# A change to a kernel

A Trainium2 kernel in raw Bass. Each change is traced through the code before it is run; then its result is given, and at the end why.

## The inputs

From the reference program:

~~~python
D_MODEL = 2048
BATCH = 1
SEQ = 256
DEPTH = 1
RMS_EPS = 1e-6
ATTN_HEADS = 16
ATTN_HEAD_DIM = 128
Q_LORA = 512
KV_LORA = 256
IDX_HEADS = 16
IDX_DIM = 64
INDEX_TOPK = 256
Q_BLOCK = 128
SSM_EXPAND = 2
SSM_INNER = SSM_EXPAND * D_MODEL
SSM_HEAD_DIM = 64
SSM_HEADS = SSM_INNER // SSM_HEAD_DIM
SSM_GROUPS = 8
SSM_HEADS_PER_GROUP = SSM_HEADS // SSM_GROUPS
SSM_STATE = 128
SSM_CONV = 4
SSM_CONV_DIM = SSM_INNER + 2 * SSM_GROUPS * SSM_STATE
SSM_CHUNK = 256
PEER_HEADS = 8
PEER_NKEYS = 128
PEER_EXPERTS = PEER_NKEYS * PEER_NKEYS
PEER_KEY_DIM = 128
PEER_TOPK = 16
PEER_BLOCK = 128
IN_WIDTHS = (Q_LORA, KV_LORA, IDX_DIM, IDX_HEADS, SSM_INNER, SSM_CONV_DIM, SSM_HEADS, D_MODEL, D_MODEL)
IN_WIDTH = sum(IN_WIDTHS)
IN_OFFSETS = tuple(int(o) for o in np.cumsum(IN_WIDTHS)[:-1])
kernel_name = "hybrid_dsa_mamba2_peer_block"
_drawn_inputs = setup_inputs
def setup_inputs(seed: int = 0) -> dict:
    key = jax.random.key(seed)
    ks = jax.random.split(key, 26)
    L = DEPTH
    f32 = jnp.float32
    def nrm(k, shape, fan_in):
        return jax.random.normal(k, shape, f32) * (fan_in ** -0.5)
    def gain(k, n):
        return 1.0 + 0.02 * jax.random.normal(k, (L, n), f32)
    dt0 = jnp.exp(jax.random.uniform(ks[13], (L, SSM_HEADS), f32, minval=float(np.log(1e-3)), maxval=float(np.log(1e-1))))
    return {
        "x": jax.random.normal(ks[0], (BATCH, SEQ, D_MODEL), f32),
        "g_norm1": gain(ks[1], D_MODEL),
        "w_in": nrm(ks[2], (L, D_MODEL, IN_WIDTH), D_MODEL),
        "g_cq": gain(ks[3], Q_LORA),
        "g_ckv": gain(ks[4], KV_LORA),
        "w_uq": nrm(ks[5], (L, Q_LORA, ATTN_HEADS * ATTN_HEAD_DIM), Q_LORA),
        "w_ukv": nrm(ks[6], (L, KV_LORA, ATTN_HEADS * 2 * ATTN_HEAD_DIM), KV_LORA),
        "g_qn": gain(ks[7], ATTN_HEAD_DIM),
        "g_kn": gain(ks[8], ATTN_HEAD_DIM),
        "w_iq": nrm(ks[9], (L, Q_LORA, IDX_HEADS * IDX_DIM), Q_LORA),
        "w_o_attn": nrm(ks[10], (L, ATTN_HEADS * ATTN_HEAD_DIM, D_MODEL), ATTN_HEADS * ATTN_HEAD_DIM),
        "conv_w": nrm(ks[11], (L, SSM_CONV, SSM_CONV_DIM), SSM_CONV),
        "conv_b": 0.02 * jax.random.normal(ks[12], (L, SSM_CONV_DIM), f32),
        "dt_bias": dt0 + jnp.log(-jnp.expm1(-dt0)),
        "a_log": jnp.log(jax.random.uniform(ks[14], (L, SSM_HEADS), f32, minval=1.0, maxval=16.0)),
        "d_skip": 1.0 + 0.1 * jax.random.normal(ks[15], (L, SSM_HEADS), f32),
        "g_ssm": gain(ks[16], SSM_INNER),
        "w_o_ssm": nrm(ks[17], (L, SSM_INNER, D_MODEL), SSM_INNER),
        "w_out": nrm(ks[18], (L, D_MODEL, D_MODEL), D_MODEL),
        "g_norm2": gain(ks[19], D_MODEL),
        "w_peer_q": nrm(ks[20], (L, D_MODEL, PEER_HEADS * 2 * PEER_KEY_DIM), D_MODEL),
        "peer_keys": nrm(ks[21], (L, PEER_HEADS, 2, PEER_NKEYS, PEER_KEY_DIM), PEER_KEY_DIM),
        "peer_u": nrm(ks[22], (L, PEER_EXPERTS, D_MODEL), D_MODEL),
        "peer_v": nrm(ks[23], (L, PEER_EXPERTS, D_MODEL), PEER_HEADS),
    }
def setup_inputs(seed=0):
    import zlib
    import numpy as np
    out = dict(_drawn_inputs(seed))
    spreads = {}
    factors = {'g_cq': 3.142,
     'g_ckv': 5.605,
     'g_qn': 6.281,
     'g_kn': 7.519,
     'g_ssm': 16.726,
     'conv_b': 3.958,
     'g_norm2': 7.468}
    for name, (base, spread) in spreads.items():
        noise = np.random.default_rng([zlib.crc32(name.encode()), seed]).standard_normal(out[name].shape)
        drawn = base * np.exp(spread * noise) if base else spread * noise
        out[name] = __import__('jax').numpy.asarray(drawn.astype(out[name].dtype))
    for name, factor in factors.items():
        out[name] = (out[name] * factor).astype(out[name].dtype)
    return out
~~~

## The kernel

This version passes the check below. Parts that the changes do not touch are left out, as marked.

~~~python
from contextlib import ExitStack
import concourse.bass as bass
from concourse import mybir
ALU = mybir.AluOpType
ACT = mybir.ActivationFunctionType
AX = mybir.AxisListType
F32 = mybir.dt.float32
F32R = mybir.dt.float32r
I32 = mybir.dt.int32
U32 = mybir.dt.uint32
P = 128
BANK = 512
PIECE_KC = 2
RING = 4
AHEAD = RING - 1
GATHERS = 8
EARLY = 4
NEG = -1.0e30
# ... lines 19 to 24 left out
        self.eng, self.sem, self.n, self.offset = eng, sem, 0, 0
    def mark(self, instruction):
        instruction.then_inc(self.sem, 1)
        self.n += 1
        return self.n
# ... lines 30 to 34 left out
    def enter(self, index, per_trip, first=0):
        self.n -= first * per_trip
        self.start, self.per = self.n, per_trip
# ... lines 38 to 41 left out
def hybrid_block(nc, x, g_norm1, w_in, g_cq, g_ckv, w_uq, w_ukv, g_qn, g_kn, w_iq, w_o_attn,
                 conv_w, conv_b, dt_bias, a_log, d_skip, g_ssm, w_o_ssm, w_out,
                 g_norm2, w_peer_q, peer_keys, peer_u, peer_v, out):
    T, D = x.shape[1], x.shape[2]
    NT = T // P
    KC = D // P
    QL, KVL = g_cq.shape[1], g_ckv.shape[1]
    HD = g_qn.shape[1]
    HEADS = w_uq.shape[2] // HD
    IDXH = 16
    IDXD = w_iq.shape[2] // IDXH
    TOPK = T // 4
    SH = dt_bias.shape[1]
    INNER = g_ssm.shape[1]
    SG = 8
    GH = SH // SG
    SHD = INNER // SH
    CONVD = conv_w.shape[2]
    CC = CONVD // P
    XC = INNER // P
# ... lines 62 to 66 left out
    c_cq = 0
    c_ckv = c_cq + QL
# ... lines 69 to 72 left out
    c_bc = c_xbc + INNER
    c_dt = c_xbc + CONVD
# ... lines 75 to 81 stand in the diff
    n_ya = n_attn + J * J_P
    n_ssm = n_ya + 4 * KP
    G_P = 4 * KP
    n_wout = n_ssm + SG * G_P
# ... lines 86 to 93 stand in the diff
        size = 4
        for s in shape[1:]:
            size *= s
        t = nc.alloc_sbuf_tensor_at(name, shape, dtype, offset=top[0])
        top[0] += (size + 31) // 32 * 32
# ... lines 99 to 108 stand in the diff
    iota_i = sb("iota_i", [P, PK], I32)
    COLS = 5 * CC + KC + XC + (QL + KVL) // P + 2 + KC
    columns = sb("columns", [P, COLS])
    steps_bc = sb("steps_bc", [P, 3, SH])
# ... lines 113 to 118 left out
    da_split = sb("da_split", [P, 4, SH], F32R)
# ... lines 120 to 122 left out
    w_raw = sb("w_raw", [P, RING, PIECE_KC, BANK])
# ... lines 124 to 132 left out
    cqt_hi = sb("cqt_hi", [P, QL // P, T], F32R)
    cqt_lo = sb("cqt_lo", [P, QL // P, T], F32R)
    ckvt_hi = sb("ckvt_hi", [P, KVL // P, T], F32R)
    ckvt_lo = sb("ckvt_lo", [P, KVL // P, T], F32R)
    r_qi = top[0]
    qi_t = sb("qi_t", [P, IDXH * IDXD // P, T])
    r_after_qi = top[0]
    ki_t = sb("ki_t", [P, T])
# ... lines 141 to 144 left out
    keep = sb("keep", [P, 3 * P])
# ... lines 146 to 165 left out
    cqn = sb("cqn", [P, NT, QL])
# ... lines 167 to 170 left out
    sp = sb("sp", [P, 8, NT * SH])
# ... lines 172 to 175 left out
    ya = sb("ya", [P, NT, D])
# ... lines 177 to 179 left out
    per_head_g = sb("per_head_g", [P, 5, GH])
    da_g = sb("da_g", [P, 4, GH], F32R)
    gain_g = sb("gain_g", [P, 4])
    mix_t = sb("mix_t", [P, GH, 3 * P])
# ... lines 184 to 235 left out
    with ExitStack() as ctx:
        def sem(name):
            return ctx.enter_context(nc.semaphore(name))
        acc = [ctx.enter_context(nc.psum_tensor(f"acc{i}", [P, 2, BANK], F32)) for i in "AB"]
        A, B = acc
        small = ctx.enter_context(nc.psum_tensor("small", [P, 2, BANK], F32))
        pair_d = ctx.enter_context(nc.psum_tensor("pair_d", [P, 2, BANK], F32))
        raw_landed = [sem(f"raw_landed{i}") for i in range(RING)]
# ... lines 244 to 246 left out
        acc_free_act = sem("acc_free_act")
        acc_free_dve = sem("acc_free_dve")
        small_full = sem("small_full")
        small_free_act = sem("small_free_act")
        small_free_dve = sem("small_free_dve")
# ... lines 252 to 255 left out
        consts = sem("consts")
# ... lines 257 to 259 left out
        pool_passed = sem("pool_passed")
# ... lines 261 to 278 left out
        probs = sem("probs")
        heads_full = sem("heads_full")
# ... lines 281 to 286 stand in the diff
        y_gated = sem("y_gated")
# ... lines 288 to 308 left out
        U_first = 9
# ... lines 310 to 312 left out
        J_AD = 3
        J_U, J_ACT, J_DVE = 12, 4, 8
        sf_act_j, sf_dve_j = IDXH, U_first + 4 + 1
        U_ssm = U_attn + J * J_U
        G_U, G_ACT, G_DVE = 12, 10, 2
        sf_act_g, sf_dve_g = sf_act_j + J * J_ACT, sf_dve_j + J * J_DVE
        U_late = U_ssm + SG * G_U
        sf_act_l, sf_dve_l = sf_act_g + SG * G_ACT, sf_dve_g + SG * G_DVE
        T_j = 8 + 3
        T_g = T_j + J * 2
        T_l = T_g + SG * 2
        af_dve_j, af_act_j = 3, 2
# ... lines 325 to 335 stand in the diff
        def gate_loads(trips, k):
# ... lines 337 to 339 left out
        class At:
            def __init__(self, k, index=0, per=0):
                self.k, self.index, self.per = k, index, per
            def plus(self, n):
                return At(self.k + n, self.index, self.per)
            def count(self, add=0):
# ... lines 346 to 351 stand in the diff
                    per += gate_loads(1, 0)
                elif self.k >= n_wout:
                    loads += gate_loads(SG, 0)
                return self.index * (per * 16) + loads * 16 if self.per else loads * 16
# ... lines 356 to 358 left out
        def done(eng, at):
            eng.wait_ge(w_used, at.count(1))
        block = ctx.enter_context(nc.Block())
        @block.sync
        def _(sp):
            for t in range(NT):
                sp.dma_start(x_sb[:, t, :], x[0, t * P:(t + 1) * P, :]).then_inc(x_landed[t], 16)
            def piece(n, local, w, row0, col0, width=BANK):
                slot = local % RING
                if not (isinstance(n, int) and n < RING):
                    sp.wait_ge(lo_split, n - RING + 1)
                src = w[0, bass.ds(row0, PIECE_KC * P), bass.ds(col0, width)]
                sp.dma_start(w_raw[:, slot, :, 0:width],
                             src.rearrange("(k p) n -> p k n", p=P)).then_inc(raw_landed[slot], 16)
            def full_block(n, local, w, col0, width=BANK):
                for j in range(KP):
                    piece(n + j, local + j, w, j * PIECE_KC * P, col0, width)
            def gate_block(n, local, g):
                for j in range(KP):
                    slot = (local + j) % RING
                    sp.wait_ge(lo_split, n + j - RING + 1)
                    half = BANK // 2
                    for b in range(2):
                        src = w_in[0, j * PIECE_KC * P:(j + 1) * PIECE_KC * P,
# ... lines 383 to 390 stand in the diff
                for j in range(2):
                    piece(n_idx + 2 * b + j, 2 * b + j, w_iq, j * PIECE_KC * P, b * BANK)
# ... lines 393 to 419 left out
        def _(pool):
            steps = Steps(pool, pool_step)
            def select(t, pattern, base, channel, fill):
                steps.wait()
                return pool.affine_select(out=t, in_=t, pattern=pattern, compare_op=ALU.is_ge, fill=fill,
                                          base=base, channel_multiplier=channel)
            steps.mark(pool.memset(ident[:, :], 0.0))
            steps.mark(pool.memset(tri[:, :], 1.0))
# ... lines 428 to 434 stand in the diff
                                          base=0, pattern=[[-1, P]], channel_multiplier=1))
            steps.mark(select(tri[:, :], [[1, P]], 0, -1, 0.0))
            for t in range(NT):
# ... lines 438 to 452 stand in the diff
                pool.wait_ge(acc_free_dve, j * J_AD + af_dve_j)
                pool.tensor_copy(conv_g[:, :, :], taps[:, :, bass.ds(j * 4 + XC, 4)]).then_inc(conv_g_ready, 1)
            pool.wait_ge(steps_landed, 48)
            pool.wait_ge(da_lo, 1)
            pool.wait_ge(small_free_dve, sf_dve_j)
# ... lines 458 to 463 left out
            with pool.Fori(0, SG) as g:
                pool.wait_ge(small_free_dve, g * G_DVE + sf_dve_g)
                pool.tensor_copy(conv_g[:, :, :], taps[:, :, bass.ds(g * 4, 4)]).then_inc(group_ready, 1)
                pool.tensor_copy(bc_g[:, :, :], bc_pairs[:, :, bass.ds(g, 1), :].rearrange("p k g t -> p k (g t)")).then_inc(group_ready, 1)
                pool.tensor_copy(per_head_g[:, :, :], per_head[:, :, bass.ds(g * GH, GH)]).then_inc(group_ready, 1)
# ... lines 469 to 474 stand in the diff
                                       x_tok[:, t, :].rearrange("p (h c) -> p h c", c=SHD),
                                       per_head_g[:, 4, :].unsqueeze(2).broadcast_to([P, GH, SHD]),
                                       ALU.mult).then_inc(skip_ready, 1)
                pool.wait_ge(acc_free_act, g * 2 + (af_act_g + 2))
# ... lines 479 to 519 left out
        def _(act):
# ... lines 521 to 527 left out
            def tick(at):
                if at.per or at.k + AHEAD < n_all:
                    split(at.plus(AHEAD))
            def full(u):
                act.wait_ge(small_full, u + 1)
            def turn_hi(u, bank, dst, gain, first):
                full(u)
                for i in range(2):
                    ins = act.activation(dst[:, first + i, :], small[:, bank, i * T:(i + 1) * T], ACT.Copy,
                                         scale=1.0 if gain is None else gain[:, first + i:first + i + 1])
                ins.then_inc(turned_hi, 1)
# ... lines 539 to 564 left out
            c_cqg = 5 * CC + KC + XC
            act.wait_ge(small_free_dve, 1)
            for r in range(2):
# ... lines 568 to 574 stand in the diff
                if n == KP - 1:
                    done(act, At(n))
# ... lines 577 to 603 stand in the diff
            for h in range(IDXH):
                full(U_idx + h)
                if h >= 2:
# ... lines 607 to 620 stand in the diff
                act.activation(q_raw[:, :, :, :].rearrange("p t h d -> p (t h d)"),
                               B[:, :, :].rearrange("p t n -> p (t n)"), ACT.Copy).then_inc(acc_free_act, 1)
# ... lines 623 to 649 left out
                for r in range(2):
                    act.wait_ge(heads_full, j * 2 + (r + 1))
                    act.activation(attn_hi[:, bass.ds(j * 4 + 2 * r, 2), :].rearrange("p h t -> p (h t)"),
                                   A[:, r, :], ACT.Copy).then_inc(turned_hi, 1)
                done(act, at(11))
                act.wait_ge(conv_g_ready, j + 1)
                for c in range(4):
# ... lines 657 to 669 stand in the diff
            with act.Fori(0, SG) as g:
                def at(k):
                    return At(n_ssm + k, g, G_P)
                def use(k):
                    return g * G_U + (U_ssm + k)
# ... lines 675 to 681 left out
                act.wait_ge(group_ready, g * 5 + 5)
                for k in range(4):
                    tick(at(KP + k))
                    for i in (2 * k, 2 * k + 1):
# ... lines 686 to 692 stand in the diff
                        act.activation(x_ch[:, :, :], x_ch[:, :, :], ACT.Silu).then_inc(conv_act, 1)
                for k in range(4, 6):
                    tick(at(KP + k))
                for t in range(NT):
                    full(use(8 + t))
                    act.activation(x_tok[:, t, :], small[:, t, :], ACT.Copy).then_inc(small_free_act, 1)
# ... lines 699 to 781 left out
        def _(dve):
# ... lines 783 to 789 left out
            def tick(at):
                if at.per or at.k + AHEAD < n_all:
                    split(at.plus(AHEAD))
# ... lines 793 to 821 left out
            def turn_lo(count, bank, hi, lo, gain, first):
                dve.wait_ge(turned_hi, count)
                for i in range(2):
                    ins = dve.scalar_tensor_tensor(
                        lo[:, first + i, :], small[:, bank, i * T:(i + 1) * T],
                        1.0 if gain is None else gain[:, first + i:first + i + 1],
                        hi[:, first + i, :].bitcast(F32), ALU.mult, ALU.subtract)
                ins.then_inc(small_free_dve, 1)
# ... lines 830 to 837 left out
            dve.tensor_copy(columns[:, :], small[:, 0, 0:COLS]).then_inc(small_free_dve, 1)
            dve.wait_ge(small_free_dve, 1)
            g1 = columns[:, 5 * CC:5 * CC + KC]
            c_cqg = 5 * CC + KC + XC
            for r in range(2):
# ... lines 843 to 849 stand in the diff
                if n == KP - 1:
                    dve.wait_ge(squared, NT)
                    rsqrt(NT, QL)
# ... lines 853 to 858 stand in the diff
                    for t in range(NT):
                        dve.tensor_scalar(ckvn[:, t, :], B[:, t, 0:KVL], rstd[:, t:t + 1], None, ALU.mult)
                    for t in range(NT):
                        dve.tensor_copy(kidx2[:, t], B[:, t, KVL:KVL + IDXD].unsqueeze(1).broadcast_to([P, 2, IDXD]))
                    for t in range(NT):
# ... lines 864 to 883 stand in the diff
                    step(dve.tensor_tensor(sp[:, 3, :], sp[:, 3, :], sp[:, 2, :], ALU.mult))
                    step(dve.tensor_tensor(sp[:, 4, :], sp[:, 3, :], sp[:, 3, :], ALU.mult))
# ... lines 886 to 892 left out
                    step(dve.tensor_tensor(dt, sp[:, 5, :], sp[:, 0, :], ALU.add))
                    for t in range(NT):
# ... lines 895 to 902 stand in the diff
            for h in range(IDXH):
                dve.wait_ge(small_free_act, h + 1)
# ... lines 905 to 918 left out
            dve.wait_ge(consts, N_CONSTS)
            step(dve.tensor_tensor(score[:, :, :], score[:, :, :], causal[:, :, :], ALU.min))
            for t in range(NT):
                for _ in range(TOPK // 8):
# ... lines 923 to 928 stand in the diff
            with dve.Fori(0, J) as j:
                def at(k):
                    return At(n_attn + k, j, J_P)
# ... lines 932 to 939 stand in the diff
                tick(at(3))
                dve.wait_ge(squared, j * 5 + (2 * NT + 5))
                dve.tensor_reduce(ss[:, 8:16], sq[:, :, :], AX.X, ALU.add).then_inc(sq_used, 1)
# ... lines 943 to 983 left out
                for r in range(2):
                    dve.wait_ge(turned_hi, j * 2 + (T_j + r + 1))
                    heads = bass.ds(j * 4 + 2 * r, 2)
# ... lines 987 to 996 stand in the diff
                steps.enter(g, CONV_STEPS + RSQRT_STEPS)
                for k in range(KP):
                    tick(at(k))
                conv_taps(x_ch, B, g * 4 + (4 * J + 4))
                dve.wait_ge(cb_full, g + 1)
                dve.wait_ge(group_ready, g * 5 + 5)
                for k in range(4):
                    tick(at(KP + k))
                    for i in (2 * k, 2 * k + 1):
                        dve.wait_ge(small_free_act, g * G_ACT + (sf_act_g + i + 1))
                        dve.scalar_tensor_tensor(mix_t[:, i, 0:2 * P], mix_t[:, i, 0:2 * P], per_head_g[:, 2, i:i + 1],
                                                 pair_d[:, 0, 0:2 * P], ALU.mult, ALU.mult)
                        dve.scalar_tensor_tensor(mix_t[:, i, 2 * P:3 * P], mix_t[:, i, 2 * P:3 * P],
                                                 per_head_g[:, 3, i:i + 1], pair_d[:, 0, 2 * P:3 * P],
                                                 ALU.mult, ALU.mult).then_inc(mixed_t, 1)
                for k in range(4, 9):
                    tick(at(KP + k))
                dve.wait_ge(y_full, g + 1)
                dve.wait_ge(acc_free_act, g * 2 + (af_act_g + 1))
                for t in range(NT):
                    dve.wait_ge(skip_ready, g * NT + (t + 1))
                    dve.tensor_tensor(y_skip[:, t, :], y_skip[:, t, :], pair_d[:, t, :], ALU.add).then_inc(y_taken, 1)
# ... lines 1019 to 1176 left out
        def _(pe):
            def piece(at, width, acc_out, hi, lo, kc, first, last, channels):
                slot = at.k % RING
                pe.wait_ge(lo_split, at.count(1))
                for i in range(PIECE_KC):
                    start, stop = first and i == 0, last and i == PIECE_KC - 1
                    if channels:
                        for c in range(4):
                            o = chan(acc_out, c)
                            wh = w_hi[:, slot, i, c * P:(c + 1) * P]
                            wl = w_lo[:, slot, i, c * P:(c + 1) * P]
                            ah, al = hi[:, kc + i, :], lo[:, kc + i, :]
                            pe.matmul(o, wh, ah, start=start and c % 2 == 0, stop=False, skip_group_check=True)
                            pe.matmul(o, wh, al, start=False, stop=False, skip_group_check=True)
                            ins = pe.matmul(o, wl, ah, start=False, stop=stop, skip_group_check=True)
                    else:
                        for t in range(NT):
                            o = acc_out[:, t, 0:width]
                            wh, wl = w_hi[:, slot, i, 0:width], w_lo[:, slot, i, 0:width]
                            ah, al = hi[:, kc + i, t * P:(t + 1) * P], lo[:, kc + i, t * P:(t + 1) * P]
                            pe.matmul(o, ah, wh, start=start, stop=False)
                            pe.matmul(o, ah, wl, start=False, stop=False)
                            ins = pe.matmul(o, al, wh, start=False, stop=stop)
                ins.then_inc(w_used, 1)
            def pieces(at, which, width, acc_out, channels=False):
                for k in which:
                    piece(at.plus(k), width, acc_out, act_hi, act_lo, PIECE_KC * k, k == 0, k == KP - 1, channels)
            def transpose_to(out, in_, n=P):
                return pe.transpose(out, in_, ident[0:n, 0:n])
            def turn(bank, src, first):
                for i in range(2):
                    for t in range(NT):
                        ins = transpose_to(small[:, bank, i * T + t * P:i * T + (t + 1) * P],
                                           src[:, t, (first + i) * P:(first + i + 1) * P])
                ins.then_inc(small_full, 1)
# ... lines 1212 to 1224 left out
            for k in range(KP):
                pe.wait_ge(small_free_dve, U_turn_x + k + 1)
# ... lines 1227 to 1249 stand in the diff
                half = slice(IDXD * (h % 2), IDXD * (h % 2) + IDXD)
                if h >= 2:
                    pe.wait_ge(small_free_act, h - 1)
                for t in range(NT):
                    ins = pe.matmul(small[:, (U_idx + h) % 2, t * T:(t + 1) * T], qi_t[half, h // 2, t * P:(t + 1) * P],
                                    ki_t[half, :], start=True, stop=True)
                ins.then_inc(small_full, 1)
# ... lines 1257 to 1268 stand in the diff
                def act_free(n):
                    pe.wait_ge(small_free_act, j * J_ACT + (sf_act_j + n))
                def dve_free(n):
                    pe.wait_ge(small_free_dve, j * J_DVE + (sf_dve_j + n))
# ... lines 1273 to 1345 left out
            with pe.Fori(0, SG) as g:
                def at(k):
                    return At(n_ssm + k, g, G_P)
                def act_free(n):
                    pe.wait_ge(small_free_act, g * G_ACT + (sf_act_g + n))
                pe.wait_ge(acc_free_act, g * 2 + af_act_g)
                pe.wait_ge(acc_free_dve, g * 5 + (af_dve_g - 2))
                pieces(at(0), range(KP), BANK, B, True)
                pe.wait_ge(group_ready, g * 5 + 5)
                pe.wait_ge(acc_free_dve, g * 5 + af_dve_g)
# ... lines 1356 to 1358 left out
                pe.wait_ge(small_free_dve, g * G_DVE + sf_dve_g)
                for k in range(KP):
                    pieces(at(KP), range(k, k + 1), BANK, A)
# ... lines 1362 to 1376 stand in the diff
                            act_free(7 + t)
# ... lines 1378 to 1384 stand in the diff
                    pe.matmul(pair_d[:, 0, cols], mix_t[:, i, 0:P], x_tok[:, 0, cols], start=True, stop=True)
                    pe.matmul(pair_d[:, 1, cols], mix_t[:, i, P:2 * P], x_tok[:, 0, cols], start=True, stop=False)
                    ins = pe.matmul(pair_d[:, 1, cols], mix_t[:, i, 2 * P:3 * P], x_tok[:, 1, cols], start=False, stop=True)
                ins.then_inc(y_full, 1)
                pe.wait_ge(acc_free_dve, g * 5 + (af_dve_g + 1))
                pieces(at(2 * KP), range(0, 6), BANK, B)
                pe.wait_ge(yn_ready, g * NT + NT)
                for r in range(2):
                    turn(r, z_act, 2 * r)
                pieces(at(2 * KP), range(6, 8), BANK, B)
                pe.wait_ge(small_free_dve, g * G_DVE + (sf_dve_g + 2))
                for d, o in enumerate((A, B, A, pair_d)):
                    if d < 2:
                        pe.wait_ge(acc_free_act, g * 2 + (af_act_g + 1 + d))
                    if d == 2:
                        pe.wait_ge(acc_free_dve, g * 5 + (af_dve_g + 2))
# ... lines 1401 to 1487 left out
~~~

## The check

Each version is built for the chip and then run in the instruction-level simulator with its race detector on. The run must end, and the outputs must be finite and agree with the reference within bounds. A version can fail by a data race, a semaphore race, a deadlock, NaN or inf, wrong values, a read of memory that it has not written, or a refusal by the build. The simulator fills memory that was never written with NaN and refuses most reads of bytes that still belong to an earlier tile.

## Change 1, to the kernel above

~~~diff
--- before.py
+++ after.py
@@ -75,7 +75,7 @@
     c_gate = c_dt + SH
     KP = KC // PIECE_KC
     n_first = 0
-    n_idx = n_first + 3 * KP
+    n_idx = n_first + 2 * KP
     n_attn = n_idx + 4
     J = 4
     J_P = 2 + 2 + KP
@@ -86,8 +86,9 @@
     n_pq = n_wout + 4 * KP
     n_all = n_pq + 4 * KP
     assert all(n % RING == 0 for n in (n_idx, n_attn, J_P, n_ya, n_ssm, G_P, n_wout, n_pq, n_all))
+    IN2 = KVL + IDXD + IDXH + SH
     def width_of(at):
-        return BANK if at.per or at.k >= n_idx else (QL, KVL + IDXD + IDXH, SH)[(at.k - n_first) // KP]
+        return BANK if at.per or at.k >= n_idx else (QL, IN2)[(at.k - n_first) // KP]
     top = [(nc.sbuf_base + 63) // 64 * 64]
     most = [0]
     def sb(name, shape, dtype=F32):
@@ -99,10 +100,7 @@
         most[0] = max(most[0], top[0])
         return t
     ident = sb("ident", [P, P])
-    ident_r = sb("ident_r", [P, P], F32R)
-    cum_rhs0 = sb("cum_rhs0", [P, 3, P], F32R)
-    cum_rhs1 = sb("cum_rhs1", [P, 2, P], F32R)
-    future_r = sb("future_r", [P, P], F32R)
+    cum_rhs = sb("cum_rhs", [P, 2, P], F32R)
     tri = sb("tri", [P, P])
     ones = sb("ones", [P, P])
     iota16 = sb("iota16", [P, PK])
@@ -281,6 +279,7 @@
         group_ready = sem("group_ready")
         cb_full = sem("cb_full")
         mixed_t = sem("mixed_t")
+        causal_t = sem("causal_t")
         skip_ready = sem("skip_ready")
         y_full = sem("y_full")
         y_taken = sem("y_taken")
@@ -325,11 +324,12 @@
         af_dve_y, af_act_y = af_dve_j + J * J_AD, af_act_j + 3 * J
         af_dve_g, af_act_g = af_dve_y, af_act_y + 4
         af_dve_l, af_act_l = af_dve_g + 5 * SG, af_act_g + 2 * SG
-        N_CONSTS = 7
-        FIRST_TOP = KP + 2
+        N_CONSTS = 2
+        CQ_AT = (4, 5)
+        FIRST_TOP = KP
         TOP_TICKS = 3
         X1_AT = (4, 5)
-        SCORES_AT = 2
+        SCORES_AT = 0
         UNIT_ROWS = 2 * PK
         def slot_of(i, early):
             return i % EARLY if early else (i + EARLY) % GATHERS
@@ -346,6 +346,7 @@
                 return self.index * self.per + (self.k + add) if self.per else self.k + add
             def landed(self):
                 loads, per = self.k // RING + 1, self.per // RING
+                loads += min(max(self.k // RING + 1 - KP // RING, 0), KP // RING)
                 if self.per == G_P:
                     trip, k = divmod(self.k - n_ssm, G_P)
                     loads += gate_loads(trip, k)
@@ -383,8 +384,13 @@
                                    bass.ds(g * half + (c_gate + b * D), half)]
                         sp.dma_start(w_raw[:, slot, :, b * half:(b + 1) * half],
                                      src.rearrange("(k p) n -> p k n", p=P)).then_inc(raw_landed[slot], 16)
-            for b, col in enumerate((c_cq, c_ckv, c_dt)):
-                full_block(n_first + b * KP, b * KP, w_in, col, width_of(At(n_first + b * KP)))
+            full_block(n_first, 0, w_in, c_cq, QL)
+            for j in range(KP):
+                n = n_first + KP + j
+                piece(n, n, w_in, j * PIECE_KC * P, c_ckv, IN2 - SH)
+                src = w_in[0, j * PIECE_KC * P:(j + 1) * PIECE_KC * P, c_dt:c_dt + SH]
+                sp.dma_start(w_raw[:, n % RING, :, IN2 - SH:IN2],
+                             src.rearrange("(k p) n -> p k n", p=P)).then_inc(raw_landed[n % RING], 16)
             for i, v in enumerate((dt_bias, a_log, d_skip)):
                 sp.dma_start(steps_bc[:, i, :], v[0:1, :].broadcast_to([P, SH])).then_inc(steps_landed, 16)
             for b in range(2):
@@ -428,7 +434,6 @@
             steps.mark(pool.memset(ones[:, :], 1.0))
             steps.mark(pool.memset(causal[:, :, :], FAR))
             steps.mark(pool.memset(keep_c[:, :], 0.0))
-            steps.mark(pool.memset(keep[:, 0:P], 0.0))
             steps.mark(pool.iota(iota_i[:, :], pattern=[[1, PK]], base=0, channel_multiplier=0))
             steps.wait()
             steps.mark(pool.affine_select(out=ident[:, :], in_=ident[:, :], compare_op=ALU.not_equal, fill=1.0,
@@ -438,15 +443,10 @@
                 steps.mark(select(causal[:, t, :], [[-1, T]], t * P, 1, -FAR))
             steps.mark(select(keep_c[:, 0:P], [[-1, P]], 0, 1, NEG))
             steps.mark(select(keep_c[:, P:3 * P], [[-1, T]], P, 1, NEG))
-            steps.mark(select(keep[:, 0:P], [[1, P]], 0, -1, NEG))
             steps.mark(pool.tensor_copy(iota16[:, :], iota_i[:, :]))
             steps.wait()
-            pool.tensor_copy(ident_r[:, :], ident[:, :]).then_inc(consts, 1)
-            for i, t in enumerate((tri, ones, ones)):
-                pool.tensor_copy(cum_rhs0[:, i, :], t[:, :]).then_inc(consts, 1)
-            for i in range(2):
-                pool.tensor_copy(cum_rhs1[:, i, :], tri[:, :]).then_inc(consts, 1)
-            pool.tensor_copy(future_r[:, :], keep[:, 0:P]).then_inc(consts, 1)
+            for i, t in enumerate((tri, ones)):
+                pool.tensor_copy(cum_rhs[:, i, :], t[:, :]).then_inc(consts, 1)
             taps = columns[:, 0:(TAPS + 1) * CC].rearrange("p (k c) -> p k c", c=CC)
             pool.wait_ge(small_free_dve, 1)
             with pool.Fori(0, J) as j:
@@ -469,6 +469,12 @@
                 pool.tensor_copy(da_g[:, :, :], da_split[:, :, bass.ds(g * GH, GH)].bitcast(F32)).then_inc(group_ready, 1)
                 pool.tensor_copy(gain_g[:, :], columns[:, bass.ds(g * 4 + (5 * CC + KC), 4)]).then_inc(group_ready, 1)
                 pool.wait_ge(group_ready, g * 5 + 5)
+                pool.wait_ge(mixed_t, g * GH + GH)
+                pool.sem_inc(pool_passed, 1)
+                for b in (0, 2):
+                    diagonal = mix_t[:, :, b * P:(b + 1) * P]
+                    pool.affine_select(out=diagonal, in_=diagonal, pattern=[[0, GH], [1, P]], compare_op=ALU.is_ge,
+                                       fill=0.0, base=0, channel_multiplier=-1).then_inc(causal_t, 1)
                 pool.wait_ge(small_free_act, g * G_ACT + (sf_act_g + G_ACT))
                 for t in range(NT):
                     pool.tensor_tensor(y_skip[:, t, :].rearrange("p (h c) -> p h c", c=SHD),
@@ -568,7 +574,7 @@
                 turn_hi(U_turn_x + r, (U_turn_x + r) % 2, act_hi, g1, 2 * r)
             for n in range(AHEAD):
                 split(At(n))
-            for n in range(3 * KP):
+            for n in range(2 * KP + 4):
                 tick(At(n))
                 if n + 2 < KP:
                     turn_hi(U_turn_x + n + 2, (U_turn_x + n) % 2, act_hi, g1, 2 * (n + 2))
@@ -577,27 +583,27 @@
                     for t in range(NT):
                         act.activation(sq_flat[:, t * BANK:t * BANK + QL], A[:, t, 0:QL], ACT.Square,
                                        accum_out=ss[:, t:t + 1]).then_inc(squared, 1)
+                if n - KP in CQ_AT:
+                    r = CQ_AT.index(n - KP)
+                    turn_hi(U_first + r, (U_first + r) % 2, cqt_hi, columns[:, c_cqg:c_cqg + 4], 2 * r)
                 if n == 2 * KP - 1:
                     done(act, At(n))
                     act.wait_ge(acc_free_dve, 1)
                     for t in range(NT):
                         act.activation(sq_flat[:, t * BANK:t * BANK + KVL], B[:, t, 0:KVL], ACT.Square,
                                        accum_out=ss[:, t:t + 1]).then_inc(squared, 1)
-                    for r in range(2):
-                        turn_hi(U_first + r, (U_first + r) % 2, cqt_hi, columns[:, c_cqg:c_cqg + 4], 2 * r)
-                if n == 3 * KP - 1:
-                    turn_hi(U_first + 2, U_first % 2, ckvt_hi, columns[:, c_cqg + 4:c_cqg + 6], 0)
+                if n == n_idx:
                     act.wait_ge(sp_in, 1)
                     act.activation(sp[:, 2, :], sp[:, 1, :], ACT.Exp).then_inc(sp_exp, 1)
                     act.wait_ge(steps_landed, 48)
                     act.activation(sp[:, 7, 0:SH], steps_bc[:, 1, :], ACT.Exp).then_inc(sp_exp, 1)
-            for n in range(4):
-                tick(At(n_idx + n))
-                if n % 2:
-                    done(act, At(n_idx + n))
-                    act.activation(qi_t[:, 4 * (n // 2):4 * (n // 2) + 4, :].rearrange("p c t -> p (c t)"),
-                                   (B if n == 1 else A)[:, :, :].rearrange("p b n -> p (b n)"),
+                if n in (n_idx + 1, n_idx + 3):
+                    b = (n - n_idx) // 2
+                    done(act, At(n))
+                    act.activation(qi_t[:, 4 * b:4 * b + 4, :].rearrange("p c t -> p (c t)"),
+                                   (A, B)[b][:, :, :].rearrange("p b n -> p (b n)"),
                                    ACT.Copy).then_inc(acc_free_act, 1)
+            turn_hi(U_first + 2, U_first % 2, ckvt_hi, columns[:, c_cqg + 4:c_cqg + 6], 0)
             act.wait_ge(da_ready, 1)
             act.activation(da_split[:, 0:2, :], sp[:, 6, :].rearrange("p (t h) -> p t h", t=NT),
                            ACT.Copy).then_inc(da_hi, 1)
@@ -607,14 +613,14 @@
                     act.wait_ge(relu_used, h - 1)
                 act.activation(relu[:, h % 2].rearrange("p t s -> p (t s)"), small[:, (U_idx + h) % 2, :],
                                ACT.Relu).then_inc(small_free_act, 1)
+            for k in range(2):
+                tick(At(n_attn + k))
             q_gain, k_gain = columns[:, c_cqg + 6:c_cqg + 7], columns[:, c_cqg + 7:c_cqg + 8]
             with act.Fori(0, J) as j:
                 def at(k):
                     return At(n_attn + k, j, J_P)
                 def use(k):
                     return j * J_U + (U_attn + k)
-                tick(at(0))
-                tick(at(1))
                 done(act, at(1))
                 act.wait_ge(acc_free_dve, j * J_AD + (af_dve_j - 1))
                 act.activation(sq_flat[:, :], B[:, :, :].rearrange("p t n -> p (t n)"), ACT.Square).then_inc(squared, 1)
@@ -657,13 +663,16 @@
                     act.activation(bc_t[:, bass.ds(j * 4 + c, 1), :].rearrange("p c t -> p (c t)"), chan(pair_d, c),
                                    ACT.Identity, bias=conv_g[:, TAPS, c:c + 1],
                                    scale=conv_g[:, TAPS - 1, c:c + 1]).then_inc(conv_biased, 1)
-            with act.Fori(0, 2) as d:
-                for k in range(2 * KP):
-                    tick(At(n_ya + k, d, 2 * KP))
-                    if k % KP == KP - 1:
-                        done(act, At(n_ya + k, d, 2 * KP))
-                        act.activation(ya[:, :, bass.ds(d * (2 * BANK) + k // KP * BANK, BANK)],
-                                       (B if k < KP else A)[:, :, :], ACT.Copy).then_inc(acc_free_act, 1)
+                tick(at(J_P))
+                tick(at(J_P + 1))
+            for k in range(4 * KP):
+                if k >= 2:
+                    tick(At(n_ya + k))
+                if k % KP == KP - 1:
+                    b = k // KP
+                    done(act, At(n_ya + k))
+                    act.activation(ya[:, :, b * BANK:(b + 1) * BANK],
+                                   (B, A)[b % 2][:, :, :], ACT.Copy).then_inc(acc_free_act, 1)
             act.wait_ge(acc_free_dve, af_dve_y)
             for c in range(4):
                 act.activation(bc_t[:, 4 * c:4 * c + 4, :], bc_t[:, 4 * c:4 * c + 4, :], ACT.Silu).then_inc(conv_act, 1)
@@ -686,7 +695,7 @@
                         full(use(i))
                         act.activation(mix_t[:, i, 0:2 * P], small[:, i % 2, 0:2 * P], ACT.Exp,
                                        bias=per_head_g[:, 0, i:i + 1])
-                        act.activation(mix_t[:, i, 2 * P:3 * P], small[:, i % 2, 2 * P:3 * P], ACT.Exp,
+                        act.activation(mix_t[:, i, 2 * P:3 * P], small[:, i % 2, P:T], ACT.Exp,
                                        bias=per_head_g[:, 1, i:i + 1]).then_inc(small_free_act, 1)
                     if k == 3:
                         act.wait_ge(acc_free_dve, g * 5 + (af_dve_g + 1))
@@ -843,7 +852,7 @@
                 turn_lo(r + 1, (U_turn_x + r) % 2, act_hi, act_lo, g1, 2 * r)
             for n in range(AHEAD):
                 split(At(n))
-            for n in range(3 * KP):
+            for n in range(2 * KP + 4):
                 tick(At(n))
                 if n + 2 < KP:
                     turn_lo(n + 2 + 1, (U_turn_x + n) % 2, act_hi, act_lo, g1, 2 * (n + 2))
@@ -853,6 +862,9 @@
                     for t in range(NT):
                         ins = dve.tensor_scalar(cqn[:, t, :], A[:, t, 0:QL], rstd[:, t:t + 1], None, ALU.mult)
                     ins.then_inc(acc_free_dve, 1)
+                if n - KP in CQ_AT:
+                    r = CQ_AT.index(n - KP)
+                    turn_lo(8 + r + 1, (U_first + r) % 2, cqt_hi, cqt_lo, columns[:, c_cqg:c_cqg + 4], 2 * r)
                 if n == 2 * KP - 1:
                     dve.wait_ge(squared, 2 * NT)
                     rsqrt(NT, KVL)
@@ -864,20 +876,14 @@
                         ins = dve.tensor_scalar(widx[:, t, :], B[:, t, KVL + IDXD:KVL + IDXD + IDXH],
                                                 IDXH ** -0.5 * IDXD ** -0.5, None, ALU.mult)
                     ins.then_inc(acc_free_dve, 1)
-                    for r in range(2):
-                        turn_lo(8 + r + 1, (U_first + r) % 2, cqt_hi, cqt_lo, columns[:, c_cqg:c_cqg + 4], 2 * r)
-                if n == 3 * KP - 1:
-                    turn_lo(11, U_first % 2, ckvt_hi, ckvt_lo, columns[:, c_cqg + 4:c_cqg + 6], 0)
-                    dve.wait_ge(small_full, U_first + 4)
-                    dve.tensor_copy(ki_t[:, :], small[:, (U_first + 3) % 2, 0:T]).then_inc(small_free_dve, 1)
-                    done(dve, At(n))
                     dve.wait_ge(steps_landed, 48)
                     for t in range(NT):
-                        steps.mark(dve.tensor_tensor(sp[:, 0, t * SH:(t + 1) * SH], A[:, t, 0:SH], steps_bc[:, 0, :], ALU.add))
+                        steps.mark(dve.tensor_tensor(sp[:, 0, t * SH:(t + 1) * SH], B[:, t, IN2 - SH:IN2], steps_bc[:, 0, :], ALU.add))
                     steps.wait()
                     dve.tensor_scalar(sp[:, 1, :], sp[:, 0, :], -1.0, None, ALU.mult).then_inc(acc_free_dve, 1)
                     dve.wait_ge(acc_free_dve, 3)
                     dve.tensor_tensor(sp[:, 1, :], sp[:, 1, :], sp[:, 0, :], ALU.min).then_inc(sp_in, 1)
+                if n == n_idx:
                     dve.wait_ge(sp_exp, 2)
                     step(dve.tensor_scalar(sp[:, 3, :], sp[:, 2, :], 2.0, None, ALU.add))
                     step(dve.reciprocal(sp[:, 3, :], sp[:, 3, :]))
@@ -895,8 +901,9 @@
                         ins = dve.scalar_tensor_tensor(sp[:, 6, t * SH:(t + 1) * SH], sp[:, 7, 0:SH], -1.0,
                                                        per_head[:, 2 + t, :], ALU.mult, ALU.mult)
                     ins.then_inc(da_ready, 1)
-            for n in range(4):
-                tick(At(n_idx + n))
+            turn_lo(11, U_first % 2, ckvt_hi, ckvt_lo, columns[:, c_cqg + 4:c_cqg + 6], 0)
+            dve.wait_ge(small_full, U_first + 4)
+            dve.tensor_copy(ki_t[:, :], small[:, (U_first + 3) % 2, 0:T]).then_inc(small_free_dve, 1)
             dve.wait_ge(da_hi, 1)
             dve.tensor_tensor(da_split[:, 2:4, :], sp[:, 6, :].rearrange("p (t h) -> p t h", t=NT),
                               da_split[:, 0:2, :].bitcast(F32), ALU.subtract).then_inc(da_lo, 1)
@@ -923,6 +930,7 @@
                     seen = score[:, t, 0:(t + 1) * P]
                     step(dve.max(m8[:, :], seen))
                     step(dve.match_replace(seen, m8[:, :], seen, TAKEN))
+                tick(At(n_attn + t))
             step(dve.tensor_scalar(keep[:, 0:P], score[:, 0, 0:P], -FAR * 1.1, NEG, ALU.is_gt, ALU.mult))
             step(dve.tensor_scalar(keep[:, P:3 * P], score[:, 1, :], -FAR * 1.1, NEG, ALU.is_gt, ALU.mult))
             step(dve.tensor_tensor(keep[:, :], keep[:, :], keep_c[:, :], ALU.min))
@@ -932,8 +940,6 @@
                 def use(k):
                     return j * J_U + (U_attn + k)
                 steps.enter(j, RSQRT_STEPS + 1 + 4 * 2 + 4 + CONV_STEPS)
-                tick(at(0))
-                tick(at(1))
                 dve.wait_ge(squared, j * 5 + (2 * NT + 1))
                 dve.tensor_reduce(ss[:, 0:8], sq[:, :, :], AX.X, ALU.add).then_inc(sq_used, 1)
                 tick(at(2))
@@ -987,10 +993,11 @@
                     dve.tensor_tensor(attn_lo[:, heads, :], A[:, r, :].rearrange("p (h t) -> p h t", h=2),
                                       attn_hi[:, heads, :].bitcast(F32), ALU.subtract).then_inc(acc_free_dve, 1)
                 conv_taps(bc_t, pair_d, j * 4 + 4, j * 4)
+                tick(at(J_P))
+                tick(at(J_P + 1))
                 steps.leave(J)
-            with dve.Fori(0, 2) as d:
-                for k in range(2 * KP):
-                    tick(At(n_ya + k, d, 2 * KP))
+            for k in range(2, 4 * KP):
+                tick(At(n_ya + k))
             with dve.Fori(0, SG) as g:
                 def at(k):
                     return At(n_ssm + k, g, G_P)
@@ -1227,23 +1234,24 @@
                 pieces(At(0), range(k, k + 1), QL, A)
                 if k + 2 < KP:
                     turn_x(k + 2)
-            pieces(At(KP), range(KP), KVL + IDXD + IDXH, B)
-            pe.wait_ge(acc_free_dve, 1)
-            for r in range(2):
-                turn((U_first + r) % 2, cqn, 2 * r)
-            pieces(At(2 * KP), range(KP), SH, A)
-            pe.wait_ge(acc_free_dve, 2)
+            for k in range(KP):
+                pieces(At(KP), range(k, k + 1), IN2, B)
+                if k in CQ_AT:
+                    if k == CQ_AT[0]:
+                        pe.wait_ge(acc_free_dve, 1)
+                    r = CQ_AT.index(k)
+                    turn((U_first + r) % 2, cqn, 2 * r)
             pe.wait_ge(small_free_dve, S0_dve + 2)
+            for b, o in ((0, A), (1, B)):
+                if b:
+                    pe.wait_ge(acc_free_dve, 3)
+                for k in range(2):
+                    piece(At(n_idx + 2 * b + k), BANK, o, cqt_hi, cqt_lo, 2 * k, k == 0, k == 1, True)
             turn((U_first + 2) % 2, ckvn, 0)
             for t in range(NT):
                 ins = transpose_to(small[:, (U_first + 3) % 2, t * P:(t + 1) * P],
                                    kidx2[:, t].rearrange("p a d -> p (a d)"))
             ins.then_inc(small_full, 1)
-            for b, o in ((0, B), (1, A)):
-                if b:
-                    pe.wait_ge(acc_free_dve, 3)
-                for k in range(2):
-                    piece(At(n_idx + 2 * b + k), BANK, o, cqt_hi, cqt_lo, 2 * k, k == 0, k == 1, True)
             pe.wait_ge(small_free_dve, S0_dve + 4)
             pe.wait_ge(acc_free_act, 2)
             for h in range(IDXH):
@@ -1257,12 +1265,12 @@
             pe.wait_ge(small_free_act, IDXH)
             pe.wait_ge(da_lo, 1)
             cum = small[:, U_cum % 2, 0:NT * SH].rearrange("p (t h) -> p t h", t=NT)
-            pe.matmul(cum[:, 0, :], cum_rhs0[:, 0, :], da_split[:, 0, :], start=True, stop=False)
-            pe.matmul(cum[:, 0, :], cum_rhs0[:, 0, :], da_split[:, 2, :], start=False, stop=True)
-            pe.matmul(cum[:, 1, :], cum_rhs0[:, 1, :], da_split[:, 0, :], start=True, stop=False)
-            pe.matmul(cum[:, 1, :], cum_rhs0[:, 1, :], da_split[:, 2, :], start=False, stop=False)
-            pe.matmul(cum[:, 1, :], cum_rhs0[:, 0, :], da_split[:, 1, :], start=False, stop=False)
-            pe.matmul(cum[:, 1, :], cum_rhs0[:, 0, :], da_split[:, 3, :], start=False, stop=True).then_inc(small_full, 1)
+            pe.matmul(cum[:, 0, :], cum_rhs[:, 0, :], da_split[:, 0, :], start=True, stop=False)
+            pe.matmul(cum[:, 0, :], cum_rhs[:, 0, :], da_split[:, 2, :], start=False, stop=True)
+            pe.matmul(cum[:, 1, :], cum_rhs[:, 1, :], da_split[:, 0, :], start=True, stop=False)
+            pe.matmul(cum[:, 1, :], cum_rhs[:, 1, :], da_split[:, 2, :], start=False, stop=False)
+            pe.matmul(cum[:, 1, :], cum_rhs[:, 0, :], da_split[:, 1, :], start=False, stop=False)
+            pe.matmul(cum[:, 1, :], cum_rhs[:, 0, :], da_split[:, 3, :], start=False, stop=True).then_inc(small_full, 1)
             with pe.Fori(0, J) as j:
                 def at(k):
                     return At(n_attn + k, j, J_P)
@@ -1362,15 +1370,13 @@
                     for i in ((2 * k, 2 * k + 1) if k < 4 else ()):
                         if i >= 2:
                             act_free(i - 1)
-                        o = small[:, i % 2, 0:3 * P]
+                        o = small[:, i % 2, 0:T]
                         for part_, (ta, tb) in enumerate(((0, 1), (2, 3))):
                             pe.matmul(o, da_g[:, ta, i:i + 1].broadcast_to([P, P]),
-                                      cum_rhs0[:, :, :].rearrange("p a b -> p (a b)"), start=part_ == 0, stop=False)
-                            pe.matmul(o[:, P:3 * P], da_g[:, tb, i:i + 1].broadcast_to([P, P]),
-                                      cum_rhs1[:, :, :].rearrange("p a b -> p (a b)"), start=False, stop=False)
-                        pe.matmul(o[:, 0:P], ident_r[:, :], future_r[:, :], start=False, stop=False)
-                        pe.matmul(o[:, 2 * P:3 * P], ident_r[:, :], future_r[:, :], start=False,
-                                  stop=True).then_inc(small_full, 1)
+                                      cum_rhs[:, :, :].rearrange("p a b -> p (a b)"), start=part_ == 0, stop=False)
+                            ins = pe.matmul(o[:, P:T], da_g[:, tb, i:i + 1].broadcast_to([P, P]),
+                                            cum_rhs[:, 0, :], start=False, stop=part_ == 1)
+                        ins.then_inc(small_full, 1)
                     if k == 5:
                         pe.wait_ge(conv_act, g + (4 + 1))
                         for t in range(NT):
@@ -1378,7 +1384,7 @@
                             for c in range(4):
                                 ins = transpose_to(small[:, t, c * P:(c + 1) * P], x_ch[:, c, t * P:(t + 1) * P])
                             ins.then_inc(small_full, 1)
-                pe.wait_ge(mixed_t, g * GH + GH)
+                pe.wait_ge(causal_t, g * 2 + 2)
                 act_free(10)
                 for i in range(GH):
                     cols = slice(i * SHD, (i + 1) * SHD)
~~~

### Trace

1. Hunks in order.
- Sizes: `n_idx` goes from 3·KP to 2·KP; new `IN2`; `width_of`.
- Constants: `ident_r`, `cum_rhs0`, `cum_rhs1`, `future_r` become `cum_rhs`; new semaphore `causal_t`; `N_CONSTS` 2, `CQ_AT`, `FIRST_TOP`, `SCORES_AT`.
- `landed()`: an extra load term. Sync: block 2 uses two DMAs per piece.
- Pool: `keep` fills removed, two constant copies, two `affine_select` on `mix_t`.
- - ACT: merged first loop, qi copies, ckv turn moved, ticks shifted in the J loop, ya loop unrolled, second exp reads `P:T`.
- DVE: same merge, dt from `B`, ticks shifted.
- PE: combined block, cq turns inside it, A and B swapped for qi, `cum`, decay matmuls, wait on `causal_t`.

2. Sizes. D=2048 gives KC=16, KP=8. Then n_idx=16, n_attn=20, J_P=12, n_ya=68, n_ssm=100, G_P=32, n_wout=356, all multiples of 4. IN2=256+64+16+64=400, within BANK=512. `width_of` indexes 0 for k 0..7 and 1 for 8..15. The constants shrink, so no space sum is needed.

3. Do the landing counts match two DMAs per piece? Slot s takes one load each for pieces s and s+4, two for s+8, two for s+12: totals 1, 2, 4, 6. `landed()` gives for k=0: 1+0; k=4: 2+0; k=8: 3+min(1,2)=4; k=12: 4+2=6; k=16: 5+2=7. All agree. The Trainium skill's DMA page warns that two DMAs sharing a semaphore make intermediate values meaningless. Here the wait is for the total of both, and the next load of that slot waits on `lo_split`, so no later load can fill the count. The second DMA follows the `lo_split` wait inside `piece` and writes columns 336:400, disjoint from 0:336. This closes.

4. First loop, small banks. Units 9 and 10 use banks 1 and 0, last held by units 7 and 8. PE waited `small_free_dve` up to U_turn_x+8 during block 1, so both are free. PE turns `cqn` after pieces 12 and 13, with `acc_free_dve` ≥ 1 from DVE at n=7. ACT at n=12 has split piece 15, then waits unit 9; PE needs only pieces up to 12, split at n=9. At n=13 ACT splits 16, needing piece 12 used, already issued ahead of the turn. No cycle appears.

5. Does anything still read B when qi enters it? DVE at n=15 waits `squared` 4, so the ACT squares of B are finished. It writes `ckvn`, `kidx2`, `widx` (count 2), then reads `B[:, t, IN2 - SH:IN2]`, `steps.wait()`, and the next op raises `acc_free_dve` to 3. PE's B block waits 3. The removed `done(dve, ...)` is covered by `squared`, since ACT ran `done` on piece 15 first. A is free by count 1, and PE also waits for the cq low halves (`S0_dve + 2`). This closes.

6. The qi copies and ckv turn. ACT at n=17 copies A, at n=19 copies B, matching `(A, B)[b]` against PE's `((0, A), (1, B))`. Ticks 16..19 split 19..22, needing pieces 15..18 used; PE uses 18 after count 3, which DVE gives at n=15. At n=16 ACT waits `sp_in` from DVE n=15, and DVE waits `sp_exp` 2 from ACT n=16. Unit 11 in bank 1 comes after unit 9 was freed. `turn_lo(11, ...)` and `S0_dve + 4` keep their totals. The aliases of `qi_t` beyond `r_qi` are in left-out lines.

7. Shifted ticks. Before the J loop the ticks split 23 and 24; trip j then runs 2..13. At j=3, `at(13)` splits 20+36+13+3=72=n_ya+4, and the later loop starts at k=2, splitting n_ya+5. The load count for n_ya+3 is 9+8+1+2=20 by the loop form and 17+1+2=20 directly. ACT order across trips is unchanged: ticks 0 and 1 merely precede the back edge. The early DVE `tick(At(n_attn + t))` at t=1 splits 24 and needs PE to use piece 20. If PE first waited for something that DVE makes after that tick, it would hang. `da_lo` comes before; the start of PE's trip and the `cum` consumer are in left-out lines, so no fault can be shown. The four ya copies alternate B, A, B, A as before, four increments matching `af_act_y + 4`.

8. Decay matmuls. `cum_rhs` holds tri then ones. `o` over 0:T gets tri·da0 and ones·da0; `o[:, P:T]` adds tri·da1 with `start=False`. By the skill's PSUM page the first matmul's clear covers the bank and sets the bits of all 256 columns, so the later ones add. This repeats for the low parts 2 and 3. Tile 0 holds cum, tile 1 total plus cum. The exps read 0:2P and P:T with biases 0 and 1: the same three blocks as before. `cum` likewise gets tri·da0, then ones·da0+tri·da1. `consts` reaches exactly 2.

9. The mask. Pool keeps where t − p ≥ 0 in blocks 0 and 2, as `tri` has it; block 1 needs none. Pool waits `mixed_t` ≥ 8g+8 (8 per trip), each select raises `causal_t`, and PE waits 2g+2. At g=0: 8 and 2; g=3: 32 and 8; g=7: 64 and 16. ACT of trip g+1 writes `mix_t` after `full(use(i))`, whose matmuls come after the y matmuls of trip g on PE; the skill's TensorE page states that matmuls complete in program order. So overwrite is ordered. Pool's wait on `mixed_t` needs only DVE, ACT and earlier PE work; the x_tok transposes do not wait on `causal_t`. The selects are SBUF only, legal for Pool. `pool_passed` gains one per trip; its readers, if any, are in left-out lines.

10. Does the exponent overflow without the NEG fill? In the future triangle the argument is cum[t]−cum[s] > 0. With a near 15 and dt averaging about 0.14, 127 tokens give some 260, above 88. The exp yields inf there for several heads, then inf times dt and CB is ±inf (NaN only at exact zero). `affine_select` with `fill=0.0` replaces rather than multiplies, so these entries become 0 before PE reads. DVE works element by element and PE waits. Valid entries have arguments ≤ 0. The outputs stay finite, unless intermediate infinities are themselves refused.

11. `keep` loses its Pool fills; DVE writes `keep[:, 0:P]` and `keep[:, P:3 * P]` before the `ALU.min` reads it. `future_r` and `ident_r` have no remaining printed reader. The uses of `FIRST_TOP` and `SCORES_AT` are left out.

12. Weighing. Counts, banks and masks all agree on the printed lines. The riskiest access is PE's read of `mix_t` after an overflowing exp, closed by `pe.wait_ge(causal_t, g * 2 + 2)` and the replacing fill. The remaining danger is a refusal of the infinities on the way, then a hang through the early DVE tick. The forecast is a pass, with the infinities the main doubt.

Verdict before the run: it passes the check (chance of passing: 62 in 100).

### Result

The version produced NaN or inf.

~~~text
NonfiniteError: dt.float32@small_set+512:[[1024, 128], [1, 256]]_acted has 383 nonfinite elements, 1.1688232421875%
~~~

## Trying a fix

Step 10 found this overflow and left its refusal as a doubt. `small_set+512` with 256 columns is bank 1, columns 0:2P, an odd head's first exp; 383 of 32768 results are 1.1688 per cent. The exponent needs a bound before both exps, since `causal_t` comes too late.

~~~diff
--- before.py
+++ after.py
@@ -281,4 +281,5 @@
         mixed_t = sem("mixed_t")
         causal_t = sem("causal_t")
+        mix_bounded = sem("mix_bounded")
         skip_ready = sem("skip_ready")
         y_full = sem("y_full")
@@ -693,9 +694,6 @@
                     tick(at(KP + k))
                     for i in (2 * k, 2 * k + 1):
-                        full(use(i))
-                        act.activation(mix_t[:, i, 0:2 * P], small[:, i % 2, 0:2 * P], ACT.Exp,
-                                       bias=per_head_g[:, 0, i:i + 1])
-                        act.activation(mix_t[:, i, 2 * P:3 * P], small[:, i % 2, P:T], ACT.Exp,
-                                       bias=per_head_g[:, 1, i:i + 1]).then_inc(small_free_act, 1)
+                        act.wait_ge(mix_bounded, g * GH + (i + 1))
+                        act.activation(mix_t[:, i, :], mix_t[:, i, :], ACT.Exp).then_inc(small_free_act, 1)
                     if k == 3:
                         act.wait_ge(acc_free_dve, g * 5 + (af_dve_g + 1))
@@ -1011,4 +1009,9 @@
                     tick(at(KP + k))
                     for i in (2 * k, 2 * k + 1):
+                        dve.wait_ge(small_full, g * G_U + (U_ssm + i + 1))
+                        dve.tensor_scalar(mix_t[:, i, 0:2 * P], small[:, i % 2, 0:T], per_head_g[:, 0, i:i + 1], 0.0,
+                                          ALU.add, ALU.min)
+                        dve.tensor_scalar(mix_t[:, i, 2 * P:3 * P], small[:, i % 2, P:T], per_head_g[:, 1, i:i + 1], 0.0,
+                                          ALU.add, ALU.min).then_inc(mix_bounded, 1)
                         dve.wait_ge(small_free_act, g * G_ACT + (sf_act_g + i + 1))
                         dve.scalar_tensor_tensor(mix_t[:, i, 0:2 * P], mix_t[:, i, 0:2 * P], per_head_g[:, 2, i:i + 1],
~~~

Every exponent is now at most 0, so future entries become 1 before scaling and 0 after the Pool mask; valid entries keep their values. `mix_bounded` rises eight per trip, matching ACT's wait, and ACT still frees `small` once per head, after DVE's reads. DVE's `small_full` wait orders reuse of `mix_t` behind PE. The risks are the scalar pair with one pointer and one immediate, and a fault in later phases that the early stop hid. Chance of passing: 77 in 100.

The patched version passed the check.

The run confirms that bounding the exponents lets this version pass in the simulator; it was not run on a chip. The patch cures the fault and keeps the Pool mask. It gives up exps straight from `small`: the bound of the next head now waits behind this head's multiplies on DVE. That valid entries have exponents of at most 0, and so keep their values, rests on the biases in `per_head_g`, whose source `per_head` is filled in left-out lines; the passing run agrees with it.

## Why change 1 failed

The deciding rule is the check's: it lists "NaN or inf" as a failure beside its demand that the outputs be finite, and the run shows it applied to an activation's result on the way. Before change 1 the `ident_r` and `future_r` matmuls added `NEG` to both future triangles ahead of `Exp`, which kept those entries from overflowing.

On a chip likely only the checker objects, if `affine_select` replaces infinities by `fill=0.0`; it was not run.

The trace in hindsight. Step 10 found the overflow, then discounted it: "The outputs stay finite, unless intermediate infinities are themselves refused." The check lists "NaN or inf" apart from its demand that the outputs be finite, so the later fill could not be counted on to rescue the version. Step 8's "the same three blocks as before" holds only without the `NEG` that the removed matmuls added. Step 12 repeated the error by ranking "the infinities the main doubt" under a pass.

The printed inputs (`a_log` up to log 16, `dt_bias`) together with the removed `future_r` matmuls were enough to foresee the overflow.

Step 12's second doubt, a hang through `tick(At(n_attn + t))`, was no fault: the failing run got past that line to the `Exp` of the group loop, and the patched version, which leaves the line alone, passed. This shows it for the simulator only.

To carry over. When a change moves a causal mask from before an exponential to after it, work out whether the exponent can overflow over the entries still to be masked, and bound it there if it can; where the check refuses inf on the way, a later zero fill does not help.
